# A change to a kernel

A Trainium2 kernel in raw Bass. Each change is traced through the code before it is run; then its result is given, and at the end why.

## The inputs

From the reference program:

~~~python
D_MODEL = 1024
BATCH = 1
SEQ = 512
DEPTH = 2
DEC_BATCH = 8
DEC_SEQ = 16
PAST_LEN = 128
CHUNK = 64
N_EVEN = (DEPTH + 1) // 2
N_ODD = DEPTH // 2
N_HEADS = 8
N_KV_HEADS = 2
Q_PER_KV = N_HEADS // N_KV_HEADS
HEAD_DIM = 64
ATTN_WIDTH = N_HEADS * HEAD_DIM
KV_WIDTH = N_KV_HEADS * HEAD_DIM
WINDOW = 128
WINDOW_CHUNKS = WINDOW // CHUNK
N_BUCKETS = 32
MAX_DISTANCE = 128
CONV_WIDTH = D_MODEL // 2
CONV_K = 3
IN_WIDTH = ATTN_WIDTH + 2 * KV_WIDTH + 3 * CONV_WIDTH
MIX_WIDTH = ATTN_WIDTH + CONV_WIDTH
SPLIT_POINTS = (ATTN_WIDTH, ATTN_WIDTH + KV_WIDTH, ATTN_WIDTH + 2 * KV_WIDTH,
                ATTN_WIDTH + 2 * KV_WIDTH + CONV_WIDTH, ATTN_WIDTH + 2 * KV_WIDTH + 2 * CONV_WIDTH)
POOL_SIZES = (2, 4, 8, 16)
POOL_GROUPS = len(POOL_SIZES)
POOL_GROUP = D_MODEL // POOL_GROUPS
POOL_MAX = max(POOL_SIZES)
D_FF = 2816
EPS = 1e-6
NEG = -1e30
kernel_name = "hybrid_streaming_encoder_step"
_drawn_inputs = setup_inputs
def setup_inputs(seed: int = 0) -> dict:
    key = jax.random.key(seed)
    ks = jax.random.split(key, 20)
    f32 = jnp.float32
    def nrm(k, shape, s):
        return s * jax.random.normal(k, shape, f32)
    lc = min(WINDOW, PAST_LEN)
    return {
        "x_prompt": nrm(ks[0], (BATCH, SEQ, D_MODEL), 1.0),
        "x_sample": nrm(ks[1], (DEC_BATCH, DEC_SEQ, D_MODEL), 1.0),
        "cache_attn_k": nrm(ks[2], (N_EVEN, DEC_BATCH, lc, N_KV_HEADS, HEAD_DIM), 1.0),
        "cache_attn_v": nrm(ks[3], (N_EVEN, DEC_BATCH, lc, N_KV_HEADS, HEAD_DIM), 1.0),
        "cache_conv": nrm(ks[4], (N_EVEN, DEC_BATCH, CONV_K - 1, CONV_WIDTH), 1.0),
        "cache_pool": nrm(ks[5], (N_ODD, DEC_BATCH, POOL_MAX - 1, D_MODEL), 1.0),
        "norm_g": 1.0 + nrm(ks[6], (DEPTH, 3, D_MODEL), 0.05),
        "ffn_w_gate": nrm(ks[7], (DEPTH, 2, D_MODEL, D_FF), D_MODEL ** -0.5),
        "ffn_w_up": nrm(ks[8], (DEPTH, 2, D_MODEL, D_FF), D_MODEL ** -0.5),
        "ffn_w_down": nrm(ks[9], (DEPTH, 2, D_FF, D_MODEL), D_FF ** -0.5),
        "mix_w_in": nrm(ks[10], (N_EVEN, D_MODEL, IN_WIDTH), D_MODEL ** -0.5),
        "mix_w_out": nrm(ks[11], (N_EVEN, MIX_WIDTH, D_MODEL), MIX_WIDTH ** -0.5),
        "conv_w": nrm(ks[12], (N_EVEN, CONV_K, CONV_WIDTH), CONV_K ** -0.5),
        "attn_sinks": nrm(ks[13], (N_EVEN, N_HEADS), 0.5),
        "rel_bias_table": nrm(ks[14], (N_BUCKETS, N_HEADS), 0.5),
        "pool_w": nrm(ks[15], (N_ODD, POOL_GROUPS, POOL_GROUP, POOL_GROUP), POOL_GROUP ** -0.5),
        "pool_scale": 1.0 + nrm(ks[16], (N_ODD, D_MODEL), 0.1),
        "final_norm_g": 1.0 + nrm(ks[17], (D_MODEL,), 0.05),
    }
def setup_inputs(seed=0):
    import zlib
    import numpy as np
    out = dict(_drawn_inputs(seed))
    spreads = {}
    factors = {'attn_sinks': 35.656, 'rel_bias_table': 2.917}
    for name, (base, spread) in spreads.items():
        noise = np.random.default_rng([zlib.crc32(name.encode()), seed]).standard_normal(out[name].shape)
        drawn = base * np.exp(spread * noise) if base else spread * noise
        out[name] = __import__('jax').numpy.asarray(drawn.astype(out[name].dtype))
    for name, factor in factors.items():
        out[name] = (out[name] * factor).astype(out[name].dtype)
    return out
~~~

## The kernel

This version passes the check below. Parts that the changes do not touch are left out, as marked.

~~~python
from contextlib import ExitStack
import numpy as np
import concourse.bass as bass
from concourse import mybir
F32 = mybir.dt.float32
F32R = mybir.dt.float32r
ACT = mybir.ActivationFunctionType
ALU = mybir.AluOpType
AX = mybir.AxisListType
P = 128
D_MODEL, D_FF = 1024, 2816
SEQ, STREAMS, T_NEW = 512, 8, 16
TOKENS = SEQ + STREAMS * T_NEW
HALF = TOKENS // 2
# ... lines 15 to 23 left out
CHUNK, WINDOW, HD = 64, 128, 64
NCHUNK = SEQ // CHUNK
PAST = 128
# ... lines 27 to 33 left out
CONV_T = 4
# ... lines 35 to 52 left out
ATTN_UNITS = NCHUNK + STREAMS // 2
# ... lines 54 to 81 left out
def pooling_bands():
    out = np.zeros((P, 2 * len(POOL_SIZES), BAND), np.float32)
    r, c = np.arange(P)[:, None], np.arange(P)[None, :]
    for i, w in enumerate(POOL_SIZES):
# ... lines 86 to 90 left out
        out[:, 2 * i + 1, 0:P] = (near & (r // T_NEW == c // T_NEW)) / w - (r == c)
        out[:, 2 * i + 1, P:2 * P] = ((r // HIST == c // T_NEW) & (c % T_NEW - (r % HIST - HIST) < w)) / w
    return out
def build(nc, ins, outs):
# ... lines 95 to 99 left out
    line_dram = nc.dram_tensor("bias_lines", (8, CHUNK, LINE), F32, kind="Internal").ap()
    with ExitStack() as stack:
        keep = stack.enter_context
        def sbuf(name, shape, dt=F32):
            return keep(nc.sbuf_tensor(name, shape, dt))
        def over(name, shape, at, dt=F32):
            return nc.alloc_sbuf_tensor_at(name, shape, dt, offset=at)
        base = -(-nc.sbuf_base // 32) * 32
        x = sbuf("x", [P, KT, TOKENS])
        xg_hi = sbuf("xg_hi", [P, KT, TOKENS], F32R)
        xg_lo = sbuf("xg_lo", [P, KT, TOKENS], F32R)
        in_hi = sbuf("in_hi", [P, 2, 2, 8, P], F32R)
        in_lo = sbuf("in_lo", [P, 2, 2, 8, P], F32R)
        in_raw = sbuf("in_raw", [P, 2, 2, 8, P])
        XG_HI, XG_LO, W_HI, W_LO = (base + 20480 + i for i in (0, 20480, 40960, 57344))
        ss = sbuf("ss", [P, 2, HALF])
        rstd = sbuf("rstd", [P, 2, HALF])
        mean_r = sbuf("mean_r", [P, P], F32R)
        ident = sbuf("ident", [P, P])
        SS = base + 3 * 20480 + 3 * 16384
        ss_hi = over("ss_hi", [P, 2, HALF], SS + 2560, F32R)
        ss_lo = over("ss_lo", [P, 2, HALF], SS, F32R)
        eps = sbuf("eps", [P, 8])
        vec = sbuf("vec", [P, V_ROWS])
        sink_p = sbuf("sink_p", [P, 2, 2, 1])
        sink_s = sbuf("sink_s", [P, 1])
        row_rstd = sbuf("row_rstd", [P, 8])
        stats = sbuf("stats", [P, 3, 4])
        arena = -(-nc.sbuf_base // 32) * 32
        A_HI, A_LO = arena + 24832, arena + 24832 + 20480
        OUT_HI = arena + 68352 + 2560
        OUT_LO = OUT_HI + 8192
        assert OUT_HI + 24576 <= nc.sbuf_usable_end, (arena, nc.sbuf_usable_end)
        t1 = over("t1", [P, 2, HALF], arena + 68352)
        out_hi = over("out_hi", [P, 2, 8, P], OUT_HI, F32R)
        out_lo = over("out_lo", [P, 2, 8, P], OUT_LO, F32R)
        out_raw = over("out_raw", [P, 2, 8, P], OUT_HI + 16384)
        mix_hi = [over(f"mix_hi{i}", [P, 4, HALF], arena + 10240 * i, F32R) for i in range(3)]
        mix_lo = [over(f"mix_lo{i}", [P, 4, HALF], arena + 10240 * i + 5120, F32R) for i in range(3)]
        sums = over("sums", [P, 3, 4 * P], arena + 30720)
        HID_HI, HID_LO = arena + 36864, arena + 52224
        f_hi = over("f_hi", [P, SLOTS, TOKENS], HID_HI, F32R)
        f_lo = over("f_lo", [P, SLOTS, TOKENS], HID_LO, F32R)
        f_out_hi = over("f_out_hi", [P, 2, SLOTS, P], OUT_HI, F32R)
        f_out_lo = over("f_out_lo", [P, 2, SLOTS, P], OUT_LO, F32R)
        t2a = over("t2a", [P, HALF], OUT_HI + 6144)
        t2b = over("t2b", [P, HALF], OUT_LO + 6144)
        f_t2 = (t2a[:, :], t2b[:, :])
        p1 = over("p1", [P, HALF], W_HI + 7 * 2048)
        u2 = over("u2", [P, HALF], W_LO + 7 * 2048)
        mix_f = [over(f"mix_f{i}", [P, 4, HALF], arena + 10240 * i + 5120) for i in range(3)]
        b11_f = over("b11_f", [P, 4, HALF], HID_LO + 4 * 2560)
        b22_f = over("b22_f", [P, 4, HALF], HID_HI + 4 * 2560)
        b21_f = over("b21_f", [P, 4, HALF], arena + 30720)
        b12_f = over("b12_f", [P, 4, HALF], arena + 20480)
        a_hi = over("a_hi", [P, 8, TOKENS], A_HI, F32R)
        a_lo = over("a_lo", [P, 8, TOKENS], A_LO, F32R)
# ... lines 157 to 163 stand in the diff
        probs_t1 = over("probs_t1", [P, 2, P], arena + 21536)
        probs_both = over("probs_both", [P, 2, 3, 2, CHUNK], OUT_HI + 16384)
        bias_s = over("bias_s", [P, PAST + T_NEW], arena + 23584)
        u_tail = over("u_tail", [P, CONV_T, 18], arena + 24160)
        conv_hist = over("conv_hist", [P, CONV_T, 2 * STREAMS], arena + 24448)
        q_t = over("q_t", [P, 4 * TOKENS], OUT_HI)
        k_t = over("k_t", [P, TOKENS], OUT_HI + 10240)
        bias_p = over("bias_p", [P, 2, 2, WINDOW + CHUNK], OUT_HI + 12800)
        conv_rows = over("conv_rows", [18, CONV_T * P], arena + 16384)
        conv_y = over("conv_y", [P, CONV_T, TOKENS], A_LO + 10240)
        u_p = over("u_p", [P, 2, 2 + SEQ], A_HI + 10240)
        u_s = over("u_s", [P, 2, STREAMS, 2 + T_NEW], A_HI + 14368)
        v_t = over("v_t", [P, CHUNK + TOKENS], A_HI + 15520)
        kv_rows = over("kv_rows", [P, 4, P], A_HI + 18336)
        ck_nat = over("ck_nat", [P, STREAMS, P], A_LO + 12800)
        cconv_nat = over("cconv_nat", [16, CONV_T * P], A_LO + 16896)
        x_nat = over("x_nat", [P, 5, D_MODEL], arena)
        squares = over("squares", [P, 2, D_MODEL], A_HI + 768)
        sq_sums = over("sq_sums", [P, 2, 5], A_LO + 2080)
        factors = over("factors", [P, 5, P], A_LO + 2144)
        norm_nat = over("norm_nat", [V_REST, P], A_LO)
        rest_nat = over("rest_nat", [V_ROWS - V_REST, P], A_LO + 1568)
        y_nat = over("y_nat", [P, 5, D_MODEL], arena)
        one_hot = over("one_hot", [NBUCKETS, LINE], A_LO + 512)
        table = over("table", [NBUCKETS, 8], A_LO + 1536)
        line = over("line", [8, LINE], A_HI + 11008)
        h_rows = over("h_rows", [P, 5, D_MODEL], arena)
        h_hist = over("h_hist", [STREAMS * HIST, D_MODEL], arena + 20480)
        bands = over("bands", [P, KT, TOKENS], XG_HI)
        xg = over("xg", [P, KT, TOKENS], XG_LO)
        psum = keep(nc.psum_tensor("psum", [P, 8, 512], F32))
        def sem(name):
            return keep(nc.semaphore(name))
        in_landed = [sem(f"in_landed{i}") for i in range(2)]
        out_landed = [sem(f"out_landed{i}") for i in range(2)]
        start_landed = [sem(f"x_landed{i}") for i in range(4)]
        norm_landed, first_landed, first_hi_done, first_split = (
            sem("norm_landed"), sem("first_landed"), sem("first_hi_done"), sem("first_split"))
        vec_landed, const_landed, line_stored, bias_landed = sem("vec_landed"), sem("const_landed"), sem("line_stored"), sem("bias_landed")
        cache_landed, pool_landed = sem("cache_landed"), sem("pool_landed")
        stored = sem("stored")
        in_hi_done, in_split = sem("in_hi_done"), sem("in_split")
        out_hi_done, out_split = sem("out_hi_done"), sem("out_split")
        in_mm, in_read = sem("in_mm"), sem("in_read")
        gate_scaled, silu_done, hidden_done, hidden_hi, hidden_lo = (
            sem("gate_scaled"), sem("silu_done"), sem("hidden_done"), sem("hidden_hi"), sem("hidden_lo"))
        out_mm, x_updated = sem("out_mm"), sem("x_updated")
        sq_done, ss_done, xg_hi_done, xg_lo_done = sem("sq_done"), sem("ss_done"), sem("xg_hi_done"), sem("xg_lo_done")
        rms_done = sem("rms_done")
        ss_hi_done, ss_lo_done = sem("ss_hi_done"), sem("ss_lo_done")
        squared, totalled, factors_done = sem("squared"), sem("totalled"), sem("factors_done")
        mean_mm, rstd_done, ss_cleared = sem("mean_mm"), sem("rstd_done"), sem("ss_cleared")
        pool_ready, dve_ready, mean_ready = sem("pool_ready"), sem("dve_ready"), sem("mean_ready")
        vec_turned, vec_ready = sem("vec_turned"), sem("vec_ready")
        x_turned, x_ready, x_kept = sem("x_turned"), sem("x_ready"), sem("x_kept")
        second_landed, second_hi_done = sem("second_landed"), sem("second_hi_done")
        line_mm, line_ready = sem("line_mm"), sem("line_ready")
        u_done, tap1_done, tail_kept = sem("u_done"), sem("tap1_done"), sem("tail_kept")
        kv_turned, kv_copied = sem("kv_turned"), sem("kv_copied")
        vs_turned, ck_turned, cconv_turned = sem("vs_turned"), sem("ck_turned"), sem("cconv_turned")
        cache_copied = sem("cache_copied")
        v_cleared = sem("v_cleared")
        u_cleared, tap0_done, conv_done = sem("u_cleared"), sem("tap0_done"), sem("conv_done")
        branch_done, branch_hi, branch_lo = sem("branch_done"), sem("branch_hi"), sem("branch_lo")
# ... lines 228 to 239 left out
        def cols(half, lo=0, hi=HALF):
            return slice(half * HALF + lo, half * HALF + hi)
# ... lines 242 to 249 left out
        def row_stats(part):
            return [(slice(0, P), slice(0, 2)), (slice(0, 64), slice(2, 3))] if part == 0 else [(slice(0, P), slice(2, 5))]
# ... lines 252 to 255 left out
        def attn_views(t, a):
            if t < NCHUNK:
                dst = a[:, 0:4, t * CHUNK:(t + 1) * CHUNK].rearrange("p (a g) q -> p a g q", a=2)
# ... lines 259 to 261 left out
            for kv in range(2):
                r = slice(64 * kv, 64 * kv + 64)
                dst = a[r, 0:4, SEQ + s * T_NEW:SEQ + (s + 2) * T_NEW].rearrange("p j (s t) -> p s j t", s=2)
# ... lines 265 to 267 left out
        def conv_views(j, half, tap):
            if half == 0:
                return [(conv_y[:, j, 0:HALF], u_p[:, j % 2, tap:tap + HALF])]
            return [(conv_y[:, j, HALF:SEQ], u_p[:, j % 2, HALF + tap:SEQ + tap]),
                    (conv_y[:, j, SEQ:].rearrange("p (s t) -> p s t", s=STREAMS), u_s[:, j % 2, :, tap:tap + T_NEW])]
# ... lines 273 to 300 left out
        def _(sp):
# ... lines 302 to 327 left out
            def load_mix_out(d):
                slot = d % 2
                wait(sp, out_split, OUT_CHUNK["mix"] + d - 1)
                c = slice(d * P, d * P + P)
# ... lines 332 to 366 left out
            def load_x(tile, rows, columns, piece):
                rows, columns = slice(*rows), slice(*columns)
# ... lines 369 to 404 left out
        def _(pe):
# ... lines 406 to 562 left out
                        fast_in(fast_chunk(index, f), index if f == PLAIN else None, OUT_UNIT[phase] + 16 * g)
                    hidden = 44 * index + 2 * (f0 + gk)
                    rows = ROWS_NORM.get(NORM[after]) if g == 3 else None
                    for i in range(4):
                        for q, (j, half) in enumerate(out_order(g, i)):
                            turning = rows is not None and (i, q) == (3, 3)
                            if turning:
                                row_sums(rows, 0)
                            if turning and rows == 0:
                                turn_rows(rows, 0)
                                turn_rows(rows, 1)
                            def before_k(k):
                                if i == 0 and j == 0 and k == 0:
                                    pe.wait_ge(hidden_lo, hidden - 2 if half == 0 else hidden)
                                if g and i == 0 and (j, half) == (0, 0) and k == gk - 1:
                                    pe.wait_ge(hidden_lo, hidden - 1)
                                if g and i == 0 and (j, half) == (1, 0) and k == 0:
                                    pe.wait_ge(evac_done, 7 * fast_chunk(index, f0 + gk - 1) + 7)
                                if turning and rows == 0 and k == gk - 2:
                                    turn_rows(rows, 2)
                            out_unit(OUT_CHUNK[phase] + 8 * g + 2 * i + j, j, gk, OUT_UNIT[phase] + 16 * g + 4 * i + q, half,
                                     (f_out_hi, f_out_lo), (f_hi, f_lo), before_k, out_banks(g, i))
            pe.wait_ge(mean_ready, 1)
            def keep_busy(n):
                for _ in range(n):
                    pe.matmul(psum[:, 1, 0:P], mean_r[:].bitcast(F32), mean_r[:].bitcast(F32), start=True, stop=True)
            keep_busy(WARM[0])
            pe.wait_ge(pool_ready, 1)
            pe.wait_ge(norm_landed, 16)
            pe.transpose(psum[:, 7, 0:V_REST], norm_nat[:, :], ident[0:V_REST, 0:V_REST]).then_inc(vec_turned, 1)
            keep_busy(WARM[1])
            pe.wait_ge(start_landed[0], 16 * 3)
            turn_x(0)
            turn_x(1)
            keep_busy(WARM[2])
            pe.wait_ge(dve_ready, 1)
            ffn("ffn0", 0)
            def scores(t):
                wait(pe, scores_biased, t)
                if t == 0:
                    pe.wait_ge(in_read, IN_UNIT["mix"] + 4)
                if t == 4:
                    pe.wait_ge(in_read, IN_UNIT["mix"] + 6)
                if t < NCHUNK:
                    k0, k1 = max(t - 2, 0) * CHUNK, (t + 1) * CHUNK
                    for kv in range(2):
                        r = slice(64 * kv, 64 * kv + 64)
                        for pair in range(2):
                            last = pe.matmul(psum[:, 4 + kv, 192 * pair:192 * pair + k1 - k0],
                                             q_t[r, (4 * t + 2 * pair) * CHUNK:(4 * t + 2 * pair + 2) * CHUNK], k_t[r, k0:k1],
                                             start=True, stop=True)
# ... lines 614 to 626 stand in the diff
                wait(pe, probs_copied, t)
                wait(pe, attn_lo, t)
                if t < NCHUNK:
                    for c3 in range(min(t + 1, 3)):
                        for pair in range(2):
                            at = (c3 % 2 * 2 + pair) * P
                            last = pe.transpose(psum[:, 6 + c3 // 2, at:at + P], probs_both[:, pair, c3].rearrange("p v k -> p (v k)"), ident[:, :])
                else:
                    for pair in range(2):
                        for b, (k0, nk) in enumerate(((0, PAST), (PAST, T_NEW))):
                            last = pe.transpose(psum[0:nk, 6 + b, pair * P:pair * P + P], probs[:, 0, pair, 1 + k0:1 + k0 + nk], ident[:, :])
                last.then_inc(probs_turned, 1)
            def values(t):
                pe.wait_ge(probs_copied, t + 1)
                wait(pe, attn_lo, t)
                if t < NCHUNK:
                    chunks = min(t + 1, 3)
                    for c3 in range(chunks):
                        moving = probs_t0[:, c3] if c3 < 2 else probs_t1[:]
                        last = pe.matmul(psum[:, 7, 256:512], v_both[:, t + 1 - chunks + c3], moving.rearrange("p a q -> p (a q)"),
                                         start=c3 == 0, stop=c3 == chunks - 1)
                else:
                    for i in range(2):
                        s = 2 * (t - NCHUNK) + i
                        dst = psum[:, 7, 256 + P * i:256 + P * i + P]
                        pe.matmul(dst, cv_nat[:, s, :], probs_t0[:, 0, i], start=True, stop=False)
                        last = pe.matmul(dst, vs_nat[:, s, :], probs_t1[0:T_NEW, i], start=False, stop=True)
                last.then_inc(values_mm, 1)
            def attention_values(i):
                if 0 <= i - 2 < ATTN_UNITS:
                    values(i - 2)
            def attention_step(i):
                if 0 <= i - 1 < ATTN_UNITS:
                    turn_probs(i - 1)
                if 0 <= i < ATTN_UNITS:
                    scores(i)
            for step, (c, half) in enumerate(MIX_UNITS):
                n = IN_CHUNK["mix"] + c
                if step in (0, 1):
                    xg_ready(NORM["mix"], half)
                    if half:
                        norm_mean(NORM["mix"], half)
                in_unit(SPLIT_CHUNK["mix"] + c, n % 2, 2 * (step % 2), IN_UNIT["mix"] + step, half,
                        first_mean(NORM["mix"], (1, 4)) if step == 0 else
                        lambda t, k: attention_values(step - ATTN_FROM - 1) if (t, k) == (1, 0) else None)
                if step == 2:
                    pe.wait_ge(in_read, IN_UNIT["mix"] + 2)
                    pe.wait_ge(rstd_done, 4)
                    pe.wait_ge(v_cleared, 1)
                    for c8 in range(NCHUNK):
                        last = pe.transpose(psum[:, 6 + c8 // 4, (c8 % 4) * P:(c8 % 4 + 1) * P],
                                            v_t[:, c8 * CHUNK:c8 * CHUNK + P], ident[:, :])
                    last.then_inc(kv_turned, 1)
                    for i, src in enumerate((k_t[:, SEQ - P:SEQ], k_t[:, SEQ:], v_t[:, CHUNK + SEQ:], v_t[:, SEQ:SEQ + P])):
                        last = pe.transpose(psum[:, 4, i * P:(i + 1) * P], src, ident[:, :])
                    last.then_inc(kv_turned, 1)
                if step == 3:
                    pe.wait_ge(kv_copied, 3)
                    for s in range(STREAMS):
                        last = pe.transpose(psum[0:T_NEW, 6 + s // 4, (s % 4) * P:(s % 4 + 1) * P],
                                            v_t[:, CHUNK + SEQ + s * T_NEW:CHUNK + SEQ + (s + 1) * T_NEW], ident[:, :])
                    last.then_inc(vs_turned, 1)
                    pe.wait_ge(cache_landed, 16 * 3)
                    for j in range(CONV_T):
                        last = pe.transpose(psum[:, 4, j * 16:(j + 1) * 16], cconv_nat[:, j * P:(j + 1) * P], ident[0:16, 0:16])
                    last.then_inc(cconv_turned, 1)
                if step == 4:
                    pe.wait_ge(cache_copied, 2)
                    for s in range(STREAMS):
                        last = pe.transpose(psum[:, 6 + s // 4, (s % 4) * P:(s % 4 + 1) * P], ck_nat[:, s, :], ident[:, :])
# ... lines 697 to 703 stand in the diff
                attention_step(i)
            pe.wait_ge(tail_kept, CONV_T)
            pe.wait_ge(attn_lo, ATTN_UNITS)
            for j in range(CONV_T):
                last = pe.transpose(psum[0:18, 7, j * P:(j + 1) * P], u_tail[:, j, :], ident[:, :])
            last.then_inc(tail_turned, 1)
            for p, (d, half) in enumerate(PAIRED):
                if p in (0, 2):
                    pe.wait_ge(branch_lo, 4 + 4 * half)
                    pe.wait_ge(attn_lo, ATTN_UNITS)
                out_unit(OUT_CHUNK["mix"] + d, d, 8, OUT_UNIT["mix"] + p, half, (out_hi, out_lo), (a_hi, a_lo))
            ffn("ffn1", 1)
            ffn("ffn2", 2)
            def band(i):
                half, d = i // KT, i % KT
                g = d // 2
                if i == 0:
                    pe.wait_ge(pool_landed, 16 * 2)
                    pe.wait_ge(rows_left, 3)
                    pe.wait_ge(rows_right, 3)
                if i == 2:
                    pe.wait_ge(x_updated, OUT_UNIT["pool"])
                if i == KT:
                    pe.wait_ge(rows_left, 6)
                    pe.wait_ge(rows_right, 6)
                wait(pe, band_lo, i - 3)
                dst = psum[:, 4 + (i + 2) % 4]
                c = slice(d * P, d * P + P)
                own, first = (bands[:, 2 * g, HALF + at:HALF + at + P + HIST] for at in (0, P + 16))
                new, old = (bands[:, 2 * g + 1, HALF + k * P:HALF + (k + 1) * P] for k in range(2))
                if half == 0:
                    parts = [(h_rows[:, 0, c], first, 0), (h_rows[:, 1, c], own, 128), (h_rows[0:64, 2, c], own[0:64, 0:64], 256)]
                else:
                    parts = [(h_rows[:, 2, c], own[:, 64:], 0), (h_rows[:, 3, c], own[:, 0:P], 64), (h_rows[:, 4, c], new, 192),
                             (h_hist[:, c], old[0:STREAMS * HIST], 192)]
                for q, (rows, matrix, at) in enumerate(parts):
                    last = pe.matmul(dst[:, at:at + matrix.shape[1]], rows, matrix, start=(q == 0), stop=(q == len(parts) - 1), skip_group_check=True)
                last.then_inc(band_mm, 1)
            def pool_product(p):
                half, d = p // KT, p % KT
                g, n = d // 2, IN_CHUNK["pool"]
                if p == 0:
                    pe.wait_ge(in_split, 2 * SPLIT_CHUNK["pool"] + 2)
                wait(pe, x_updated, OUT_UNIT["pool"] + p - 1)
                pe.wait_ge(band_lo, KT * half + 2 * g + 2)
                for k in range(2):
                    block_at = (g * 2 + k) * 2 + d % 2
                    last = product(psum[:, 2 + p % 2, 0:HALF], in_hi[:, n % 2, block_at // 8, block_at % 8],
                                   in_lo[:, n % 2, block_at // 8, block_at % 8],
                                   a_hi[:, g * 2 + k, cols(half)], a_lo[:, g * 2 + k, cols(half)], k == 0, k == 1)
                last.then_inc(out_mm, 1)
            for i in range(2 * KT + 3):
# ... lines 756 to 770 left out
        def _(act):
            def ss_high(m):
                for half in range(2):
                    act.wait_ge(ss_done, 16 * (m - 1) + (16 if half else first_half_count(m)))
                    act.activation(ss_hi[:, half], ss[:, half], ACT.Copy).then_inc(ss_hi_done, 1)
# ... lines 776 to 784 left out
            def rows_out(r, i):
# ... lines 786 to 788 left out
                act.activation((h_rows, y_nat)[r][lo:hi, tile, 0:512], psum[lo:hi, 2 * rows_pair(r, i)], ACT.Copy,
                               scale=row_rstd[lo:hi, tile:tile + 1]).then_inc(rows_left, 1)
            def square(i, tile, lo, hi, b):
                columns = slice(0, D_MODEL) if b is None else slice(512 * b, 512 * b + 512)
# ... lines 793 to 803 left out
            def first_hi(t, b):
                act.activation(in_hi[:, 0, t, 4 * b:4 * b + 4], in_raw[:, 0, t, 4 * b:4 * b + 4], ACT.Copy).then_inc(in_hi_done if b else first_hi_done, 1)
            def second_hi(t, b):
                act.activation(in_hi[:, 1, t, 4 * b:4 * b + 4], in_raw[:, 1, t, 4 * b:4 * b + 4], ACT.Copy).then_inc(in_hi_done if b else second_hi_done, 1)
            def in_hi_tile(slot, t):
                act.activation(in_hi[:, slot, t], in_raw[:, slot, t], ACT.Copy).then_inc(in_hi_done, 1)
# ... lines 810 to 813 left out
            def out_hi_split(to, d, value, k, used):
                act.wait_ge(out_landed[d % 2], value)
                wait(act, out_mm, used)
                act.activation(to[:, d % 2, 0:k], out_raw[:, d % 2, 0:k], ACT.Copy).then_inc(out_hi_done, 1)
            def fast_hi_split(to, src):
                act.activation(weight_slots(in_hi, *to), src, ACT.Copy).then_inc(fast_hi, 1)
            def block_split(name):
                hi, _, made = block_parts[name]
                act.activation(hi[:], made[:], ACT.Copy).then_inc(block_hi, 1)
            def toward_norm(m, p, d, half, v):
# ... lines 824 to 826 left out
                if m in SPLIT_NORM:
                    act.activation(xg_hi[:, d, cols(half)], x[:, d, cols(half)], ACT.Copy,
                                   scale=vec[:, bass.ds(8 * m + d, 1)]).then_inc(xg_hi_done, 1)
            def start_high(i):
                half, d = i // 8, i % 8
                act.wait_ge(x_turned, i + 1)
                act.activation(xg_hi[:, d, cols(half)], psum[:, turn_bank(i), 0:HALF], ACT.Copy, scale=vec[:, d:d + 1]).then_inc(xg_hi_done, 1)
            def start_copy(i):
                half, d = i // 8, i % 8
                wait(act, xg_lo_done, i + 1)
                act.activation(x[:, d, cols(half)], psum[:, turn_bank(i), 0:HALF], ACT.Copy).then_inc(x_ready, 1)
            def start_tile(i):
                half, d = i // 8, i % 8
                act.wait_ge(x_turned, i + 1)
                act.activation(x[:, d, cols(half)], psum[:, turn_bank(i), 0:HALF], ACT.Copy).then_inc(x_ready, 1)
# ... lines 842 to 886 left out
            def hidden_split(i, half, done, b):
                act.wait_ge(hidden_done, done)
                act.activation(f_hi[:, i, cols(half)], f_t2[b], ACT.Copy).then_inc(hidden_hi, 1)
            def ffn(phase, index):
# ... lines 891 to 916 left out
                for g, gk in enumerate(GROUPS):
                    f0 = sum(GROUPS[:g])
                    for f in range(f0, f0 + gk) if g else ():
# ... lines 920 to 926 left out
                        act.activation(p1[:, :], psum[:, 0, 0:HALF], ACT.Copy).then_inc(p1_done, 1)
# ... lines 928 to 979 left out
            act.activation(vec[:, 0:V_REST], psum[:, 7, 0:V_REST], ACT.Copy).then_inc(vec_ready, 1)
# ... lines 981 to 1010 left out
            act.activation(vec[:, V_REST:], psum[:, 7, V_REST:V_ROWS], ACT.Copy).then_inc(vec_ready, 1)
            act.wait_ge(line_mm, 1)
            act.activation(line[:, :], psum[0:8, 6, 0:LINE], ACT.Copy).then_inc(line_ready, 1)
# ... lines 1014 to 1028 left out
            def exps(t):
                act.wait_ge(max_done, t + 1)
                if t < NCHUNK:
                    n = min(t + 1, 3) * CHUNK + 1
                    for kv in range(2):
                        for pair in range(2):
                            q = 2 * kv + pair
                            act.activation(probs[:, kv, pair, 0:n], probs[:, kv, pair, 0:n], ACT.Exp,
                                           bias=stats[:, 0, q:q + 1], accum_out=stats[:, 1, q:q + 1]).then_inc(exp_done, 1)
                else:
                    n = PAST + T_NEW + 1
                    for i in range(2):
                        act.activation(probs[:, 0, i, 0:n], probs[:, 0, i, 0:n], ACT.Exp,
                                       bias=stats[:, 0, i:i + 1], accum_out=stats[:, 1, i:i + 1]).then_inc(exp_done, 2)
            def copy_probs(t):
                act.wait_ge(probs_turned, t + 1)
                if t < NCHUNK:
                    first = min(t + 1, 2)
                    last = act.activation(probs_t0[:, 0:first].rearrange("p c a q -> p (c a q)"), psum[:, 6, 0:256 * first], ACT.Copy)
                    rest = 0 if t < 2 else P
                else:
                    act.activation(probs_t0[:, 0].rearrange("p a q -> p (a q)"), psum[:, 6, 0:2 * P], ACT.Copy)
                    rest = T_NEW
                if rest:
                    last = act.activation(probs_t1[0:rest].rearrange("p a q -> p (a q)"), psum[0:rest, 7, 0:2 * P], ACT.Copy)
                last.then_inc(probs_copied, 1)
            def attn_out(t):
                act.wait_ge(values_mm, t + 1)
                for dst, src in attn_views(t, a_hi):
                    last = act.activation(dst, src, ACT.Copy)
                last.then_inc(attn_hi, 1)
            def attention_out(i):
                if 0 <= i - 2 < ATTN_UNITS:
                    attn_out(i - 2)
            def attention_step(i):
                if 0 <= i - 1 < ATTN_UNITS:
                    copy_probs(i - 1)
                if 0 <= i < ATTN_UNITS:
                    exps(i)
            def split_weights(step):
                if step >= 0 and MIX_UNITS[step][1]:
                    act.wait_ge(in_mm, IN_UNIT["mix"] + step + 1)
                    in_hi_split(IN_CHUNK["mix"] + MIX_UNITS[step][0] + 2)
            branch = 0
            conv = 0
            for step, (c, half) in enumerate(MIX_UNITS):
                kind, j = MIX_CHUNKS[c]
                attention_out(step - ATTN_FROM - 1)
                split_weights(step - 1)
                if step == 0:
                    ss_high(NORM["mix"])
                if step in (0, 1):
                    rms(NORM["mix"], half)
                if kind == "conv":
                    act.wait_ge(u_done, conv + 1)
                    for dst, src in conv_views(j, half, 0):
                        last = act.activation(dst, src, ACT.Copy, scale=vec[:, V_CONV + j:V_CONV + j + 1])
                    last.then_inc(tap0_done, 1)
                    conv += 1
                if kind == "gate":
                    if branch == 0:
                        act.wait_ge(kv_stored, 16 * 4)
                    for t in range(2):
                        act.wait_ge(branch_done, branch + 1)
                        act.activation(a_hi[:, 4 + 2 * j + t, cols(half)], t2[:, t], ACT.Copy).then_inc(branch_hi, 1)
                        branch += 1
                if step == 2:
                    act.wait_ge(kv_turned, 1)
                    first, second = (psum[:, bank].rearrange("p (a b) -> p a b", a=4) for bank in (6, 7))
                    act.wait_ge(v_cleared, 2)
                    act.activation(v_both[64:128, 0:4, 64:128], first[64:128, :, 64:128], ACT.Copy)
                    act.activation(v_both[0:64, 0:3, 0:64], first[0:64, 1:4, 0:64], ACT.Copy).then_inc(kv_copied, 1)
                    act.activation(v_both[64:128, 4:8, 64:128], second[64:128, :, 64:128], ACT.Copy)
                    act.activation(v_both[0:64, 3:7, 0:64], second[0:64, :, 0:64], ACT.Copy)
                    act.activation(kv_rows[:, 3], second[:, 3], ACT.Copy).then_inc(kv_copied, 1)
                    act.wait_ge(kv_turned, 2)
                    act.activation(v_both[0:64, 7, 0:64], psum[0:64, 4, 384 + 0:384 + 64], ACT.Copy)
                    act.activation(kv_rows[:, 0:3], psum[:, 4, 0:384].rearrange("p (a b) -> p a b", a=3), ACT.Copy).then_inc(kv_copied, 1)
                if step == 3:
                    act.wait_ge(vs_turned, 1)
                    act.activation(vs_nat[:, :], psum[0:T_NEW, 6:8].rearrange("p a (b c) -> p (a b) c", b=4), ACT.Copy).then_inc(cache_copied, 1)
                    act.wait_ge(cconv_turned, 1)
# ... lines 1111 to 1117 stand in the diff
                    act.wait_ge(scores_mm, ATTN_UNITS)
                    act.wait_ge(scores_biased, ATTN_UNITS)
                    for d in range(2):
                        out_hi_split(out_hi, d, OUT_LANDED["mix"][0] + 48, 8, OUT_UNIT["mix"])
            split_weights(len(MIX_UNITS) - 1)
            for i in range(len(MIX_UNITS) - ATTN_FROM - 1, ATTN_UNITS + 2):
                attention_out(i)
                attention_step(i)
            act.wait_ge(tail_turned, 1)
            act.activation(conv_rows[:, :], psum[0:18, 7, :], ACT.Copy).then_inc(tail_copied, 1)
            for p, (d, half) in enumerate(PAIRED):
                if half:
                    if d < 6:
                        out_hi_split(out_hi, d, OUT_LANDED["mix"][0] + 48 * ((d + 2) // 2 + 1), 8, OUT_UNIT["mix"] + p + 1)
                    else:
                        out_hi_split(f_out_hi, d, OUT_LANDED["ffn1"][0] + 16, GROUPS[0], OUT_UNIT["mix"] + p + 1)
                toward_norm(NORM["ffn1"], p, d, half, OUT_UNIT["mix"] + p)
            ffn("ffn1", 1)
            ffn("ffn2", 2)
            for i in range(2 * KT + 4):
                if i in (4, 5, 6):
                    rows_out(0, i - 1)
                if i < 2 * KT:
                    act.wait_ge(band_mm, i + 1)
                    act.activation(a_hi[:, i % KT, cols(i // KT)], psum[:, 4 + (i + 2) % 4, 0:HALF], ACT.Copy).then_inc(band_hi, 1)
                if i == 3:
                    row_rms(0, 1)
                if i >= 4:
                    toward_norm(NORM["ffn3"], i - 4, (i - 4) % KT, (i - 4) // KT, OUT_UNIT["pool"] + i - 4)
            act.wait_ge(out_mm, OUT_UNIT["pool"] + 16)
            in_hi_split(IN_CHUNK["ffn3"] + 1)
            ffn("ffn3", 3)
            rows_out(1, 0)
            rows_out(1, 1)
            row_rms(1, 1)
            for turn in (2, 3, 4):
                rows_out(1, turn)
        @block.vector
        def _(dve):
            def in_lo_tile(slot, c, t):
                dve.wait_ge(in_hi_done, 2 * c + t + 1)
                dve.tensor_tensor(in_lo[:, slot, t], in_raw[:, slot, t], in_hi[:, slot, t].bitcast(F32), ALU.subtract).then_inc(in_split, 1)
            def in_lo_split(slot, c):
                in_lo_tile(slot, c, 0)
                in_lo_tile(slot, c, 1)
            def out_lo_split(to_hi, to_lo, slot, c, k):
                wait(dve, out_hi_done, c + 1)
                dve.tensor_tensor(to_lo[:, slot, 0:k], out_raw[:, slot, 0:k], to_hi[:, slot, 0:k].bitcast(F32), ALU.subtract).then_inc(out_split, 1)
            def fast_lo_split(value, to, src):
                dve.wait_ge(fast_hi, value)
                dve.tensor_tensor(weight_slots(in_lo, *to), src, weight_slots(in_hi, *to).bitcast(F32), ALU.subtract).then_inc(fast_split, 1)
            def block_split(index, name):
# ... lines 1170 to 1440 left out
            def keys(t):
                return min(t + 1, 3) * CHUNK if t < NCHUNK else PAST + T_NEW
            def bias_scores(t):
                dve.wait_ge(scores_mm, t + 1)
                n = keys(t)
                if t < NCHUNK:
                    dve.tensor_copy(probs[:, :, :, 0:1], sink_p[:])
                    for kv in range(2):
                        last = dve.scalar_tensor_tensor(probs[:, kv, :, 1:1 + n],
                                                        psum[:, 4 + kv, 0:384].rearrange("p (a k) -> p a k", a=2)[:, :, 0:n], SCALE,
                                                        bias_p[:, kv, :, WINDOW + CHUNK - n:], ALU.mult, ALU.add)
                    rows = probs[:, :, :, 0:1 + n]
                    negmax, width = stats[:, 0, 0:4].rearrange("p (a b) -> p a b", a=2), 4
                else:
                    for i in range(2):
                        dve.tensor_copy(probs[:, 0, i, 0:1], sink_s[:])
                    for i in range(2):
                        last = dve.scalar_tensor_tensor(probs[:, 0, i, 1:1 + n], psum[:, 4, 192 * i:192 * i + n], SCALE,
                                                        bias_s[:, :], ALU.mult, ALU.add)
                    rows = probs[:, 0, :, 0:1 + n]
# ... lines 1461 to 1466 left out
            def scaled_probs(t):
# ... lines 1468 to 1472 left out
                for q in range(width):
                    row = probs[:, q // 2, q % 2, 1:1 + n]
                    if t < NCHUNK:
                        row_out = probs_both[:, q % 2, 0:n // CHUNK, q // 2]
                        row = row.rearrange("p (c k) -> p c k", k=CHUNK)
# ... lines 1478 to 1508 left out
            for step, (c, half) in enumerate(MIX_UNITS):
# ... lines 1510 to 1517 left out
                if kind in ("kv", "q"):
                    for t in range(2):
                        if kind == "kv":
                            parts = [((k_t[:, cols(half)], v_t[:, CHUNK + half * HALF:CHUNK + (half + 1) * HALF])[t], 0, HALF, 1)]
                        else:
                            c0, c1 = (0, 5) if half == 0 else (5, NCHUNK)
                            parts = [(q_t[:, 0:4 * SEQ].rearrange("p (c j q) -> p c j q", j=4, q=CHUNK)[:, c0:c1, 2 * j + t],
                                      0, (c1 - c0) * CHUNK, c1 - c0)]
                            if half:
                                parts += [(q_t[:, 4 * SEQ:].rearrange("p (s j t) -> p s j t", j=4, t=T_NEW)[:, :, 2 * j + t],
                                           SEQ - HALF, HALF, STREAMS)]
# ... lines 1529 to 1535 left out
                if kind == "conv":
# ... lines 1537 to 1545 left out
                    else:
                        w = SEQ - HALF
                        dve.wait_ge(cache_copied, 2)
                        dve.tensor_copy(u_s[:, j % 2, :, 0:2], conv_hist[:, j].rearrange("p (s t) -> p s t", s=STREAMS))
                        dve.tensor_tensor(u_p[:, j % 2, 2 + HALF:], t1[:, 0, 0:w], t2[:, 0, 0:w], ALU.mult)
                        dve.tensor_tensor(u_s[:, j % 2, :, 2:], t1[:, 0, w:].rearrange("p (s t) -> p s t", s=STREAMS),
                                          t2[:, 0, w:].rearrange("p (s t) -> p s t", s=STREAMS), ALU.mult).then_inc(u_done, 1)
# ... lines 1553 to 1555 left out
                    for tap, done in ((1, tap1_done), (2, conv_done)):
                        if tap == 2:
                            dve.wait_ge(tap1_done, conv)
                        for dst, src in conv_views(j, half, tap):
                            row = V_CONV + CONV_T * tap + j
                            last = dve.scalar_tensor_tensor(dst, src, vec[:, row:row + 1], dst, ALU.mult, ALU.add)
                        last.then_inc(done, 1)
                    if half:
                        dve.tensor_copy(u_tail[:, j, 0:2], u_p[:, j % 2, SEQ:SEQ + 2])
                        dve.tensor_copy(u_tail[:, j, 2:18].rearrange("p (s t) -> p s t", s=STREAMS),
                                        u_s[:, j % 2, :, T_NEW:]).then_inc(tail_kept, 1)
# ... lines 1567 to 1625 left out
        def _(pool):
# ... lines 1627 to 1631 left out
            def weight_sum(to, a, b, op):
                for part in (slice(0, 2 * P), slice(2 * P, 4 * P)):
# ... lines 1634 to 1669 left out
            pool.dma_start(line_dram, line[:, None, :].to_broadcast([8, CHUNK, LINE])).then_inc(line_stored, 16)
            for h in range(8):
                kv, pair, g = h // 4, h // 2 % 2, h % 2
                pool.dma_start(sink_s[h * T_NEW:(h + 1) * T_NEW, :],
                               bass.AP(sinks.tensor, h, [[0, T_NEW], [1, 1]])).then_inc(bias_landed, 16)
                pool.dma_start(sink_p[g * 64:g * 64 + 64, kv, pair, :],
                               bass.AP(sinks.tensor, h, [[0, CHUNK], [1, 1]])).then_inc(bias_landed, 16)
# ... lines 1677 to 1679 left out
            pool.memset(v_t[:, 0:CHUNK], 0.0).then_inc(v_cleared, 1)
            pool.memset(v_both[:], 0.0).then_inc(v_cleared, 1)
            pool.dma_start(ck_nat[:, :, :], cache_k[0].rearrange("s k n d -> k s (n d)")).then_inc(cache_landed, 16)
            pool.dma_start(cv_nat[:, :, :], cache_v[0].rearrange("s k n d -> k s (n d)")).then_inc(cache_landed, 16)
            pool.dma_start(cconv_nat[:, :], cache_conv[0].rearrange("s t c -> (s t) c")).then_inc(cache_landed, 16)
            for h in range(8):
                kv, pair, g = h // 4, h // 2 % 2, h % 2
                pool.dma_start(bias_s[h * T_NEW:(h + 1) * T_NEW, :],
                               bass.AP(line_dram.tensor, h * CHUNK * LINE + CHUNK - 1, [[LINE - 1, T_NEW], [1, PAST + T_NEW]])).then_inc(bias_landed, 16)
                pool.dma_start(bias_p[g * 64:g * 64 + 64, kv, pair, :],
                               bass.AP(line_dram.tensor, h * CHUNK * LINE + CHUNK - 1, [[LINE - 1, CHUNK], [1, WINDOW + CHUNK]])).then_inc(bias_landed, 16)
# ... lines 1691 to 1697 left out
            pool.dma_start(new_conv_p[0, 0], conv_rows[0:2, :]).then_inc(conv_stored, 16)
            pool.dma_start(new_conv_s[0].rearrange("s t c -> (s t) c"), conv_rows[2:18, :]).then_inc(conv_stored, 16)
# ... lines 1700 to 1714 left out
            for i in range(STREAMS):
                pool.dma_start(new_pool_s[0, i], h_rows[i * T_NEW + 1:(i + 1) * T_NEW, 4]).then_inc(rows_stored, 16)
# ... lines 1717 to 1720 left out
OUTPUTS = [(1, SEQ, D_MODEL), (STREAMS, T_NEW, D_MODEL), (1, 1, WINDOW, 2, HD), (1, 1, WINDOW, 2, HD), (1, 1, 2, 512),
           (1, 1, HIST, D_MODEL), (1, STREAMS, T_NEW, 2, HD), (1, STREAMS, T_NEW, 2, HD), (1, STREAMS, 2, 512),
           (1, STREAMS, HIST, D_MODEL)]
# ... lines 1724 to 1737 left out
~~~

## The check

Each version is built for the chip and then run in the instruction-level simulator with its race detector on. The run must end, and the outputs must be finite and agree with the reference within bounds. A version can fail by a data race, a semaphore race, a deadlock, NaN or inf, wrong values, a read of memory that it has not written, or a refusal by the build. The simulator fills memory that was never written with NaN and refuses most reads of bytes that still belong to an earlier tile.

## Change 1, to the kernel above

~~~diff
--- before.py
+++ after.py
@@ -157,7 +157,7 @@
         t2 = over("t2", [P, 2, HALF], arena + 65792)
         v_both = over("v_both", [P, NCHUNK, P], arena)
         vs_nat = over("vs_nat", [T_NEW, STREAMS, P], arena + 4096)
-        ck_t = over("ck_t", [P, STREAMS, P], arena + 8192)
+        ck_t = over("ck_t", [P, STREAMS, PAST + T_NEW], arena + 24704)
         cv_nat = over("cv_nat", [P, STREAMS, P], arena + 12288)
         probs = over("probs", [P, 2, 2, WINDOW + CHUNK + 1], arena + 16384)
         probs_t0 = over("probs_t0", [P, 2, 2, P], arena + 19488)
@@ -614,13 +614,10 @@
                 else:
                     for i in range(2):
                         s = 2 * (t - NCHUNK) + i
-                        new = slice(SEQ + T_NEW * s, SEQ + T_NEW * (s + 1))
                         for kv in range(2):
                             r = slice(64 * kv, 64 * kv + 64)
                             q = q_t[r, 4 * SEQ + 64 * s:4 * SEQ + 64 * (s + 1)]
-                            pe.matmul(psum[r, 4, 192 * i:192 * i + PAST], q, ck_t[r, s, :], start=True, stop=True)
-                            last = pe.matmul(psum[r, 4, 192 * i + PAST:192 * i + PAST + T_NEW], q, k_t[r, new],
-                                             start=True, stop=True)
+                            last = pe.matmul(psum[r, 4, 192 * i:192 * i + PAST + T_NEW], q, ck_t[r, s, :], start=True, stop=True)
                 last.then_inc(scores_mm, 1)
             def turn_probs(t):
                 pe.wait_ge(probs_done, t + 1)
@@ -697,7 +694,7 @@
                     last.then_inc(ck_turned, 1)
                 if step > ATTN_FROM:
                     if step == ATTN_FROM + 2:
-                        pe.wait_ge(cache_copied, 3)
+                        pe.wait_ge(cache_copied, 4)
                     attention_step(step - ATTN_FROM - 1)
             for i in range(len(MIX_UNITS) - ATTN_FROM - 1, ATTN_UNITS + 2):
                 attention_values(i)
@@ -1111,7 +1108,8 @@
                     act.activation(conv_hist[:, :, :], psum[:, 4, 0:64].rearrange("p (a b) -> p a b", a=4), ACT.Copy).then_inc(cache_copied, 1)
                 if step == 4:
                     act.wait_ge(ck_turned, 1)
-                    act.activation(ck_t[:, :], psum[:, 6:8].rearrange("p a (b c) -> p (a b) c", b=4), ACT.Copy).then_inc(cache_copied, 1)
+                    act.activation(ck_t[:, :, 0:PAST], psum[:, 6:8].rearrange("p a (b c) -> p (a b) c", b=4), ACT.Copy).then_inc(cache_copied, 1)
+                    act.activation(ck_t[:, :, PAST:], k_t[:, SEQ:].rearrange("p (s t) -> p s t", s=STREAMS), ACT.Copy).then_inc(cache_copied, 1)
                 if step > ATTN_FROM:
                     attention_step(step - ATTN_FROM - 1)
                 if step == len(MIX_UNITS) - 2:
~~~

### Trace

1. The hunks in order.
 - `ck_t` goes from `arena + 8192`, `[P, STREAMS, P]`, to `arena + 24704`, `[P, STREAMS, PAST + T_NEW]`.
 - The sample branch of `scores`: two matmuls per (stream, kv) become one, 144 columns wide, into PSUM bank 4.
 - The PE wait at `step == ATTN_FROM + 2` goes from `cache_copied` 3 to 4.
 - ACT at step 4: the copy from PSUM banks 6 and 7 now targets `ck_t[:, :, 0:PAST]`, and a second copy moves `k_t[:, SEQ:]` into `ck_t[:, :, PAST:]`, each incrementing `cache_copied`.

2. Semaphore count. Increments of `cache_copied` are one for `vs_nat`, one for `conv_hist` and now two at step 4, total 4. The waits for 2 (PE step 4, DVE conv) are met by the first two, which precede step 4 on ACT. The wait for 4 needs both step-4 copies, which depend on `ck_turned` from PE step 4. The old wait for 3 had the same dependence, so no new cycle appears.

3. New matmul. Stationary `q` is 64 rows by 64 columns and moving `ck_t[r, s, :]` is 64 by 144, both F32 and on the same partitions. Output columns are 0..143 for i=0 and 192..335 for i=1, inside the 512 of bank 4. These are the same columns that `bias_scores` reads with n = 144. `start=True` is a complete single product, so no accumulation depends on old bits.

4. New ACT read. Who writes `k_t[:, SEQ:]`? The kv branch on DVE stores `k_t[:, cols(half)]`. PE waits for `in_read` at `IN_UNIT["mix"] + 2` in step 2 before transposing `k_t[:, SEQ:]`; `ck_turned` comes later on PE and ACT waits for it, so the copy sees the keys. The source view is 8 by 16, matching the destination. The later overwrite of that region by `out_lo` follows `out_hi_done`, an ACT increment issued after the copy.

5. Placement. `ck_t` occupies 8 · 144 · 4 = 4608 bytes, arena + 24704 to arena + 29312. Its lower neighbour `conv_hist` starts at 24448 and holds 4 · 16 · 4 = 256 bytes, ending exactly at 24704. Above it, `A_HI` is `arena + 24832`, and `a_hi` has rows of 640 · 4 = 2560 bytes. So `ck_t` floats 32..671 coincide with `a_hi[:, 0, :]`, and floats 672..1151 with `a_hi[:, 1, 0:480]`. Is `a_hi` idle in rows 0 and 1 until `ck_t` is dead?

6. Writers of those rows. `attn_out(t)` on ACT writes through `attn_views(t, a_hi)`: for t < 8, `a[:, 0:4, t * CHUNK:(t + 1) * CHUNK]`. At t=0 this covers row 0 columns 0..63, which are `ck_t` floats 32..95: stream 0, cached keys 32..95. At t=3, columns 192..255 land on floats 224..287, stream 1 positions 80..143, including its new keys. Row 1 at t=0 lands on floats 672..735, in streams 4 and 5.

7. Readers. Streams 0 and 1 are first read by `scores(8)`, streams 6 and 7 by `scores(11)`. At i=8, PE runs `turn_probs(7)` with `wait(pe, attn_lo, t)`, t=7, before `scores(8)`. One `attn_lo` per unit is implied by the final wait for `ATTN_UNITS`, so `attn_out(0)` to `attn_out(6)` have landed by then. Floats 32..287 are therefore entirely replaced in streams 0 and 1.

8. Are these accesses unordered, making a race come first? The early writes precede `scores(8)` through `attn_lo`. `attn_out(7)` waits for `values_mm` 8; `values(7)` is issued at i=9, after `scores(8)`, and the Trainium skill's TensorE page says matmuls start and complete in program order. `attn_out(8)` touches row 0 columns 512..543, floats 544..575, which `scores(9)` reads; it follows `values(8)`, issued after `scores(9)`. Before `scores(10)`, `turn_probs(9)` waits for `attn_lo` 9. The printed waits order both directions; the helper `wait` itself is left out.

9. Are the replaced bytes written and finite? They hold attention output in F32R, read as F32. No NaN and no unwritten memory results.

10. Forecast. The certain fault is that sample streams score against prompt attention output in place of most cached and new keys. Softmax then weights the values wrongly, except where a sink dominates, and `sink_s` varies by head with either sign. The sample output is expected to be finite but well outside the bounds; a race report is the lesser possibility.

Verdict before the run: it gives wrong values (chance of passing: 3 in 100).

### Result

The version read memory that it had not written, or went out of bounds.

~~~text
RuntimeError: Attempt to read data for sbuf tensor ck_t_82 (id: 55) accessed memory that's potentially conflicting with
  - a_hi_77 (line 106, 
~~~

## Trying a fix

Steps 5 to 7 found this fault: the cut message names `ck_t_82` reading bytes that `a_hi_77` rewrote. A repair must supply 4608 bytes outside `a_hi`; the unused 1024 bytes before `bias_s` allow that at `arena + 8192` if four tiles shift by 512.

~~~diff
--- before.py
+++ after.py
@@ -158,9 +158,9 @@
         v_both = over("v_both", [P, NCHUNK, P], arena)
         vs_nat = over("vs_nat", [T_NEW, STREAMS, P], arena + 4096)
-        ck_t = over("ck_t", [P, STREAMS, PAST + T_NEW], arena + 24704)
-        cv_nat = over("cv_nat", [P, STREAMS, P], arena + 12288)
-        probs = over("probs", [P, 2, 2, WINDOW + CHUNK + 1], arena + 16384)
-        probs_t0 = over("probs_t0", [P, 2, 2, P], arena + 19488)
-        probs_t1 = over("probs_t1", [P, 2, P], arena + 21536)
+        ck_t = over("ck_t", [P, STREAMS, PAST + T_NEW], arena + 8192)
+        cv_nat = over("cv_nat", [P, STREAMS, P], arena + 12800)
+        probs = over("probs", [P, 2, 2, WINDOW + CHUNK + 1], arena + 16896)
+        probs_t0 = over("probs_t0", [P, 2, 2, P], arena + 20000)
+        probs_t1 = over("probs_t1", [P, 2, P], arena + 22048)
         probs_both = over("probs_both", [P, 2, 3, 2, CHUNK], OUT_HI + 16384)
         bias_s = over("bias_s", [P, PAST + T_NEW], arena + 23584)
~~~

`ck_t` ends at 12800, `cv_nat` at 16896, `probs` at 19984, `probs_t0` at 22048 and `probs_t1` at 23072, below `bias_s` at 23584. `conv_rows` now also covers the end of `cv_nat`, but its write follows `attn_lo` 12, hence the last `values`. The remaining risk is the early DMA into `cv_nat`, whose wait against the `mix_lo[1]` readers is left out; it likely covers the whole tile. A pass is expected. Chance of passing: 88 in 100.

The patched version passed the check.

The pass confirms that `ck_t` needed bytes apart from `a_hi`; the patched version was not run on a chip. The patch cures the fault and gives up only the place at `arena + 24704`: the joined 144-column matmul and the copy of the new keys stay. It uses 512 of the 1024 bytes before `bias_s`. The forecast's "unused" holds only among the attention tiles, for `mix_hi[2]`, `b12_f` and `h_hist` cover those bytes too. The forecast's "likely covers the whole tile" was a guess at the left-out wait before the DMA into `cv_nat`. That `attn_lo` 12 follows the last `values` also rests on left-out lines, those that raise `attn_lo`.

## Why change 1 failed

The deciding rule comes from the check: most reads of bytes that belong to another tile are refused, this one among them. Before the change, `ck_t` at `arena + 8192` ended at 12288, where `cv_nat` begins, well below `A_HI`, so `attn_out` could write every prompt chunk while the cached keys stayed whole until `scores(11)`. By the code's addresses a chip would multiply attention output as keys; not run.

The trace in hindsight. Steps 5 to 7 reached the real cause; the outcome class failed in step 9: "No NaN and no unwritten memory results." It asked only whether the bytes were written and finite. Step 6 had just shown `attn_out` writing those bytes as `a_hi`. Asking under which name the bytes were last written before `ck_t[r, s, :]` is read would have given the refusal, which stops the run before any output is compared.

Step 10 repeated the error by ranking wrong values first. Its values claim describes what the stored data would do, not what the simulator allows.

Recounted, the shared ranges in steps 5 and 6 and the replaced floats in step 7 hold. Step 8 does not follow `attn_out(7)` into `scores(9)`; `turn_probs(8)` waits for `attn_lo` 8 before it, so its conclusion stands. The patched version passed, so the run showed no second fault behind the first.

To carry over. When a hand-placed buffer is moved or grown, compare its byte range with every overlay that is live between its first write and its last read; if another name wrote the bytes last before one of its reads, forecast a refused read here ahead of wrong values, since the check refuses most such reads.
